# A change to a kernel

A Trainium2 kernel in Tile for eight cores. Each change is traced through the code before it is run; then its result is given, and at the end why.

## The inputs

From the reference program:

~~~python
D_MODEL = 1024
BATCH = 1
SEQ = 512
DEPTH = 1
HEAD_DIM = 64
MIX_WIDTH = D_MODEL
FOX_WIDTH = MIX_WIDTH // 2
SB_WIDTH = MIX_WIDTH - FOX_WIDTH
N_FOX_HEADS = FOX_WIDTH // HEAD_DIM
N_SB_HEADS = SB_WIDTH // HEAD_DIM
IN_PROJ_WIDTH = 3 * FOX_WIDTH + 3 * SB_WIDTH + N_FOX_HEADS
Q_BLOCK = 128
N_MEM = 256
N_XATTN_HEADS = 4
XATTN_HEAD_DIM = D_MODEL // N_XATTN_HEADS
N_GROUPS = 4
EXPERTS_PER_GROUP = 4
N_EXPERTS = N_GROUPS * EXPERTS_PER_GROUP
TOP_K_IN_GROUP = 2
D_FF_EXPERT = D_MODEL // 4
EPS = 1e-6
kernel_name = "hymba_fox_stickbreak_hmoe_layer"
_drawn_inputs = setup_float32
def setup_float32(seed: int = 0) -> dict:
    key = jax.random.key(0)
    ks = jax.random.split(key, 24)
    f32 = jnp.float32
    nrm = lambda k, shape, scale: jax.random.normal(k, shape, f32) * scale
    gain = lambda k, shape: 1.0 + 0.02 * jax.random.normal(k, shape, f32)
    L = DEPTH
    return {
        "x": jax.random.normal(ks[0], (BATCH, SEQ, D_MODEL), f32),
        "mem": jax.random.normal(ks[1], (BATCH, N_MEM, D_MODEL), f32),
        "norm_mix": gain(ks[2], (L, D_MODEL)),
        "w_in": nrm(ks[3], (L, D_MODEL, IN_PROJ_WIDTH), D_MODEL ** -0.5),
        "b_forget": 3.0 + 0.5 * jax.random.normal(ks[4], (L, N_FOX_HEADS), f32),
        "norm_fox_out": gain(ks[5], (L, FOX_WIDTH)),
        "norm_sb_out": gain(ks[6], (L, SB_WIDTH)),
        "w_out": nrm(ks[7], (L, MIX_WIDTH, D_MODEL), MIX_WIDTH ** -0.5),
        "norm_xattn": gain(ks[8], (L, D_MODEL)),
        "norm_mem": gain(ks[9], (L, D_MODEL)),
        "w_xq": nrm(ks[10], (L, D_MODEL, D_MODEL), D_MODEL ** -0.5),
        "w_xkv": nrm(ks[11], (L, D_MODEL, 2 * D_MODEL), D_MODEL ** -0.5),
        "w_xo": nrm(ks[12], (L, D_MODEL, D_MODEL), D_MODEL ** -0.5),
        "norm_ffn": gain(ks[13], (L, D_MODEL)),
        "w_router_group": nrm(ks[14], (L, D_MODEL, N_GROUPS), D_MODEL ** -0.5),
        "b_router_group": nrm(ks[15], (L, N_GROUPS), 0.01),
        "w_router_expert": nrm(ks[16], (L, D_MODEL, N_EXPERTS), D_MODEL ** -0.5),
        "b_router_expert": nrm(ks[17], (L, N_EXPERTS), 0.01),
        "w_exp_gate": nrm(ks[18], (L, N_EXPERTS, D_MODEL, D_FF_EXPERT), D_MODEL ** -0.5),
        "w_exp_up": nrm(ks[19], (L, N_EXPERTS, D_MODEL, D_FF_EXPERT), D_MODEL ** -0.5),
        "w_exp_down": nrm(ks[20], (L, N_EXPERTS, D_FF_EXPERT, D_MODEL), D_FF_EXPERT ** -0.5),
        "norm_final": gain(ks[21], (D_MODEL,)),
    }
def setup_float32(seed=0):
    import zlib
    import numpy as np
    out = dict(_drawn_inputs(seed))
    spreads = {}
    factors = {'norm_fox_out': 3.122,
     'norm_sb_out': 3.081,
     'norm_xattn': 8.0,
     'norm_mem': 8.0,
     'norm_ffn': 2.87,
     'b_router_group': 64.0,
     'b_router_expert': 6.866,
     'norm_final': 7.56}
    for name, (base, spread) in spreads.items():
        noise = np.random.default_rng([zlib.crc32(name.encode()), seed]).standard_normal(out[name].shape)
        drawn = base * np.exp(spread * noise) if base else spread * noise
        out[name] = __import__('jax').numpy.asarray(drawn.astype(out[name].dtype))
    for name, factor in factors.items():
        out[name] = (out[name] * factor).astype(out[name].dtype)
    return out
def setup_inputs():
    return {k: jnp.asarray(v).astype(jnp.bfloat16) for k, v in setup_float32(0).items()}
~~~

## The kernel

This version passes the check below. Parts that the changes do not touch are left out, as marked.

~~~python
import contextlib
import numpy as np
import ml_dtypes
import concourse.bass as bass
import concourse.tile as tile
from concourse import mybir
BF = mybir.dt.bfloat16
H16 = mybir.dt.float16
F32 = mybir.dt.float32
FR = mybir.dt.float32r
ACT = mybir.ActivationFunctionType
ALU = mybir.AluOpType
AX = mybir.AxisListType
GROUPS = [list(range(8))]
ALL8 = ("core_a", "core_b", "hbm")
PAIRS = ("core_b", "hbm", "core_a")
EPS = 1e-6
NEG = -1e30
def input_shard_spec():
    return {
        "mem": (None, ALL8, None),
        "b_forget": (None, ALL8),
        "w_xo": (None, ("core_a", "core_b"), None),
        "w_exp_gate": (None, PAIRS, None, None),
        "w_exp_up": (None, PAIRS, None, None),
        "w_exp_down": (None, PAIRS, None, None),
    }
def _tables():
    i = np.arange(128)
    r, c = i[:, None], i[None, :]
    ident = (r == c).astype(np.float32)
    mask_qk = np.where(c > r, NEG, 0.0)
    mask_kq = np.where(r > c, NEG, 0.0)
    mask_sb = np.where(r >= c, NEG, 0.0)
    ones = np.ones((128, 128))
    blk = (r // 64 == c // 64).astype(np.float32)
    tb = np.concatenate([mask_qk, mask_kq, mask_sb, ones, blk], axis=1)
    triu = np.where(r <= c, 1.0, 0.0)
    ntri = np.where(r >= c, -1.0, 0.0)
    tf = np.concatenate([triu, ntri, -ones, ones], axis=1)
    bf = ml_dtypes.bfloat16
    upto = (r <= c)[:64, :64].astype(np.float32)
    slot = np.ones((64, 1)) * (1 + np.arange(64))[None, :]
    ts = np.concatenate([upto, slot], axis=1)
    fold = (r // 2 == c // 2).astype(np.float32)
    return ident.astype(bf), ident.astype(np.float32), tb.astype(bf), tf.astype(np.float32), ts.astype(bf), fold
def kernel(tc, ins, outs):
    nc = tc.nc
    out = outs[0]
    V, S, T, P, Y = nc.vector, nc.scalar, nc.tensor, nc.gpsimd, nc.sync
    idb_d, idf_d, tb_d, tf_d, ts_d, fold_d = (nc.inline_tensor(a, name=n) for a, n in zip(
        _tables(), ("idb_const", "idf_const", "tb_const", "tf_const", "ts_const", "fold_const")))
    ET = mybir.EngineType
    es = contextlib.ExitStack()
    with es:
        cp_ = es.enter_context(tc.sbuf_pool(name="const", bufs=1))
        wp = es.enter_context(tc.sbuf_pool(name="work", bufs=1))
        ps = es.enter_context(tc.psum_pool(name="ps", bufs=8))
        def sb(shape, dt, name, tag=None):
            return wp.tile(shape, dt, name=name, tag=tag or name)
        def cb_(shape, dt, name):
            return cp_.tile(shape, dt, name=name)
        def bank(name, shape=None, dt=F32):
            return ps.tile(shape or [128, 512], dt, name=name, tag="bank")
        @contextlib.contextmanager
        def collective(shared_outs, sems):
            with tc.collective(replica_groups=GROUPS, shared_outs=shared_outs, sems=sems) as cc:
                def send(dst, src, sem, repeat=None, rearrange=None):
                    if repeat:
                        inc = cc.remote_dma_broadcast_einops(dst, src, remote_sem=cc.sems[sem], repeat=repeat)
                    else:
                        inc = cc.remote_dma_broadcast_einops(dst, src, remote_sem=cc.sems[sem], rearrange=rearrange)
                    return lambda: cc.wait_inc(cc.sems[sem], inc, acquire=[dst])
                yield cc, send
        def mm(o, l, r, start, stop=True):
            T.matmul(o, lhsT=l, rhs=r, start=start, stop=stop, skip_group_check=True)
        epst = cb_([128, 1], F32, "epst")
        V.memset(epst[:], EPS)
        def rstd(dst, src, n, name):
            t = sb(list(dst.shape), F32, f"rstd_{name}")
            S.activation(t[:], src, ACT.Ln, scale=1.0 / n, bias=epst[0:dst.shape[0], :])
            S.activation(dst, t[:], ACT.Exp, scale=-0.5)
        LNEXP = "natural_log_exp_and_others"
        es.enter_context(tc.manual_schedule(engines={ET.PE, ET.Activation, ET.DVE, ET.SP}))
        mraw = cb_([32, 1024], BF, "mraw")
        Y.dma_start(out=mraw[:], in_=ins["mem"][0])
        xraw = sb([128, 4, 1024], BF, "xraw")
        for i in range(4):
            Y.dma_start(out=xraw[:, i, :], in_=ins["x"][0, i * 128:(i + 1) * 128, :])
        idb = cb_([128, 128], BF, "idb")
        S.dma_start(out=idb[:], in_=idb_d[:, :])
        ident = idb[:]
        gst0 = cb_([16, 128], BF, "gst0")
        for i, n in enumerate(["norm_mix", "norm_mem"]):
            S.dma_start(out=gst0[i * 8:(i + 1) * 8, :], in_=ins[n][0].rearrange("(k p) -> k p", p=128))
        idf = cb_([128, 128], F32, "idf")
        P.dma_start(out=idf[:], in_=idf_d[:, :])
        identF = idf[:]
        identR = idf[:].bitcast(FR)
        S.preload_act_table_set(LNEXP)
        pid = Y.partition_id()
        w_in = ins["w_in"][0].rearrange("(k p) n -> p k n", p=128)
        wraw = sb([128, 8, 385], BF, "wraw")
        for j, base in enumerate((512, 2048, 0, 1536)):
            Y.dma_start(out=wraw[:, :, j * 64:(j + 1) * 64], in_=w_in[:, :, bass.ds(pid * 64 + base, 64)])
        Y.dma_start(out=wraw[:, :, 384:385], in_=w_in[:, :, bass.ds(pid + 3072, 1)], allow_slow_non_contiguous=True)
        tb = cb_([128, 640], BF, "tb")
        Y.dma_start(out=tb[:], in_=tb_d[:, :])
        mask_qk, mask_kq, mask_sb, ones, blk = (tb[:, i * 128:(i + 1) * 128] for i in range(5))
        for j, base in enumerate((1024, 2560)):
            Y.dma_start(out=wraw[:, :, 256 + j * 64:320 + j * 64], in_=w_in[:, :, bass.ds(pid * 64 + base, 64)])
        w_xkv = ins["w_xkv"][0].rearrange("(k p) n -> p k n", p=128)
        wkv = cb_([128, 8, 384], BF, "wkv")
        Y.dma_start(out=wkv[:, :, 0:128], in_=w_xkv[:, :, bass.ds(pid * 128, 128)])
        tf = cb_([128, 512], F32, "tf")
        Y.dma_start(out=tf[:], in_=tf_d[:, :])
        triu, onesR = tf[:, 0:128].bitcast(FR), tf[:, 384:512].bitcast(FR)
        ntri, nones = (tf[:, i * 128:(i + 1) * 128].bitcast(FR) for i in (1, 2))
        xown = cb_([64, 1024], BF, "xown")
        Y.dma_start(out=xown[:], in_=ins["x"][0, bass.ds(pid * 64, 64), :])
        Y.dma_start(out=wkv[:, :, 128:384], in_=w_xkv[:, :, bass.ds((pid // 2) * 256 + 1024, 256)])
        wxo = cb_([128, 2, 1024], BF, "wxo")
        Y.dma_start(out=wxo[:], in_=ins["w_xo"][0].rearrange("(k p) n -> p k n", p=128))
        wout = cb_([128, 8, 1024], BF, "wout")
        def load_wout():
            for h in range(2):
                Y.dma_start(out=wout[h * 64:h * 64 + 64, :, :], in_=ins["w_out"][0, h * 512:h * 512 + 512, :].rearrange("(k p) n -> p k n", p=64))
        gstage = cb_([32, 128], BF, "gstage")
        for i, n in enumerate(["norm_xattn", "norm_ffn"]):
            P.dma_start(out=gstage[i * 8:(i + 1) * 8, :], in_=ins[n][0].rearrange("(k p) -> k p", p=128))
        P.dma_start(out=gstage[16:24, :], in_=ins["norm_final"].rearrange("(k p) -> k p", p=128))
        P.dma_start(out=gstage[24:32, 0:64], in_=ins["norm_fox_out"][0].rearrange("(k p) -> k p", p=64))
        P.dma_start(out=gstage[24:32, 64:128], in_=ins["norm_sb_out"][0].rearrange("(k p) -> k p", p=64))
        bfr = cb_([128, 1], BF, "bfr")
        P.dma_start(out=bfr[:], in_=ins["b_forget"][:, :].to_broadcast([128, 1]))
        va = sb([128, 4, 128], F32, "va")
        vb = sb([128, 4, 128], F32, "vb")
        junk = sb([128, 1024], BF, "junk")
        junk2 = sb([128, 1024], BF, "junk2")
        msq = sb([32, 1024], BF, "msq")
        ssx = sb([128, 4], F32, "ssx")
        ssm = sb([32, 1], F32, "ssm")
        rsm = sb([32, 1], F32, "rsm")
        ms = sb([32, 1024], F32, "ms")
        qxz = sb([128, 8, 128], H16, "qxz")
        wz = cb_([128, 512], BF, "wz")
        V.memset(wz[:], 0.0)
        kk32 = sb([128, 512], F32, "kk")
        kb32 = sb([128, 512], F32, "kb")
        V.memset(kk32[64:128, :], 0.0)
        V.memset(kb32[0:64, :], 0.0)
        kk, kb_ = kk32[:].bitcast(FR), kb32[:].bitcast(FR)
        V.tensor_tensor_reduce(msq[:], mraw[:], mraw[:], 1.0, 0.0, ALU.mult, ALU.add, ssm[:])
        def keep_warm(n):
            warm = bank("warm")
            for _ in range(n):
                mm(warm[:], wz[:, 0:128], wz[:], True)
        keep_warm(9)
        g0p = bank("g0p", [128, 16], BF)
        T.transpose(g0p[:], gst0[:], ident[0:16, 0:16])
        g_mm = cb_([128, 16], F32, "g_mm")
        V.memset(va[:], 1.0)
        V.memset(vb[:], 0.0)
# ... lines 164 to 168 left out
        S.activation(junk[:], xraw[:, 3, :], ACT.Square, accum_out=ssx[:, 3:4])
        uT = sb([128, 8, 512], FR, "uT", "big16")
        tps = [bank(f"tp{b}", [128, 2, 512], BF) for b in range(4)]
        def x_transposes(i):
            for k in range(8):
                T.transpose(tps[k // 2][:, k % 2, i * 128:(i + 1) * 128], xraw[:, i, k * 128:(k + 1) * 128], ident)
# ... lines 175 to 178 left out
        keep_warm(3)
        V.tensor_tensor_reduce(junk2[:], xraw[:, 2, :], xraw[:, 2, :], 1.0, 0.0, ALU.mult, ALU.add, ssx[:, 2:3])
        V.tensor_scalar(ms[:], mraw[:], rsm[:], None, op0=ALU.mult)
        mtp = bank("mtp", [128, 8, 32])
        for k in range(8):
            T.transpose(mtp[:, k, :], ms[:, k * 128:(k + 1) * 128], identF[0:32, 0:32])
        rsx = sb([128, 4], F32, "rsx")
        rsxh = sb([128, 2, 4], BF, "rsxh")
        def evict(k):
            S.activation(uT[:, k, :], tps[k // 2][:, k % 2, :], ACT.Copy, scale=g_mix[:, k:k + 1])
            V.tensor_scalar(uT[:, 4 + k, :], tps[2 + k // 2][:, k % 2, :], g_mix[:, 4 + k:5 + k], None, op0=ALU.mult)
        evict(0)
        rstd(rsx[:], ssx[:], 1024, "x")
        evict(1)
        V.tensor_copy(rsxh[:, 0], rsx[:])
        V.tensor_tensor(rsxh[:, 1], rsx[:], rsxh[:, 0], op=ALU.subtract)
        evict(2)
        evict(3)
        m32 = sb([128, 8, 32], F32, "m32")
        V.tensor_tensor(m32[:], mtp[:], g_mem.unsqueeze(2).to_broadcast([128, 8, 32]), op=ALU.mult)
        wf = sb([128, 8, 385], FR, "wf", "w12")
        for j in range(4):
            P.tensor_copy(wf[:, :, j * 64:(j + 1) * 64], wraw[:, :, j * 64:(j + 1) * 64])
        P.tensor_copy(wf[:, :, 384:385], wraw[:, :, 384:385])
        P.tensor_copy(wf[:, :, 256:384], wraw[:, :, 256:384])
        P.memset(qxz[:], 0.0)
        mhl = sb([128, 8, 2, 32], H16, "mhl")
        P.tensor_copy(mhl[:, :, 0, :], m32[:])
        P.tensor_tensor(mhl[:, :, 1, :], m32[:], mhl[:, :, 0, :], op=ALU.subtract)
        mnT = sb([128, 8, 8, 2, 32], H16, "mnT", "t8a")
        mnTv = mnT[:].rearrange("p r k h t -> p r (k h t)")
        with collective([mnTv], 1) as (cc, send):
            send(mnTv, mhl[:].rearrange("p k h t -> p (k h t)"), 0, repeat="R p f -> S p R f")()
        half = P.partition_id() % 2
        mnh = sb([128, 8, 128], H16, "mnh")
        P.tensor_copy(mnh[:].rearrange("p k (r t) -> p k r t", r=4),
                      mnT[:, bass.ds(half * 4, 4), :, 0, :].rearrange("p r k t -> p k r t"))
        KO = (0, 4, 1, 5, 2, 6, 3, 7)
        def proj(p, c0, c1, n0=0, n1=8):
            for n_ in range(n0, n1):
                k = KO[n_]
                mm(p, wf[:, k, c0:c1], uT[:, k, :], n_ == 0, n_ == 7)
        qq = sb([128, 512], FR, "qq")
        vT = sb([128, 512], FR, "vT")
        fz = sb([128, 4], FR, "fz")
        fzx = sb([128, 4], FR, "fzx")
        V.memset(fzx[:].bitcast(F32), 0.0)
        pk, pq = bank("pk"), bank("pq")
        rsp = bank("rsp")
        proj(pk[:], 0, 128, 0, 4)
        for t in range(2):
            for i in range(4):
                mm(rsp[:, i * 128:(i + 1) * 128], rsxh[:, t, i:i + 1].to_broadcast([128, 128]), ident, t == 0 and i == 0)
        proj(pk[:], 0, 128, 4, 8)
        proj(pq[:], 128, 256)
        rsb = sb([128, 512], F32, "rsb")
        S.copy(rsb[:], rsp[:])
        S.preload_act_table(ACT.Softplus)
        V.scalar_tensor_tensor(kb_[64:128, :], pk[64:128, :], 0.125, rsb[64:128, :], ALU.mult, ALU.mult)
        V.scalar_tensor_tensor(kk[0:64, :], pk[0:64, :], 0.125, rsb[0:64, :], ALU.mult, ALU.mult)
        bneg = sb([128, 1], F32, "bneg")
        V.tensor_scalar(bneg[:], bfr[:], -1.0, None, op0=ALU.mult)
        V.tensor_tensor(qq[:], pq[:], rsb[:], op=ALU.mult)
        V.tensor_copy(wout[0:1, 0, 0:1], qq[0:1, 0:1])
        load_wout()
        pf_ = bank("pf_", [1, 512])
        proj(pf_[:], 384, 385)
        frow = sb([1, 512], F32, "frow")
        S.copy(frow[:], pf_[:])
        z0, z1, z2 = bank("z0"), bank("z1"), bank("z2")
        zt = [z0[:, 0:512], z1[:, 0:384], z2[:, 0:256], z1[:, 384:512]]
        spz = sb([128, 1280], FR, "spz")
        off = [0, 512, 896, 1152]
        spv = [spz[:, off[i]:off[i] + 512 - 128 * i] for i in range(4)]
        def z_mm(kb):
            mm(zt[kb], kb_[:, kb * 128:(kb + 1) * 128], qq[:, kb * 128:512], kb != 3)
            mm(zt[kb][:, 0:128], ident, mask_sb, False)
        z_mm(0)
        z_mm(1)
        z_mm(3)
        fps = bank("fps", [128, 4])
        for i in range(4):
            T.transpose(fps[:, i:i + 1], frow[:, i * 128:(i + 1) * 128], identF[0:1, 0:1])
        z_mm(2)
        V.tensor_tensor(fz[:], fps[:], rsx[:], op=ALU.mult)
        S.activation(fz[:], fz[:], ACT.Softplus, scale=-1.0, bias=bneg[:])
        S.activation(spv[0], zt[0], ACT.Softplus)
        for kb in (3, 1, 2):
            S.activation(spv[kb], zt[kb], ACT.Softplus)
        S.preload_act_table_set(LNEXP)
        s1a, s1b, s1c = bank("s1a"), bank("s1b"), bank("s1c")
        s1 = [s1b[:, 384:512], s1c[:, 0:256], s1b[:, 0:384], s1a[:, 0:512]]
        SO = (3, 1, 2, 0)
        for i in SO:
            n = (i + 1) * 128
            mm(s1[i], qq[:, i * 128:n], kk[:, 0:n], i != 0)
        for i in SO:
            mm(s1[i][:, i * 128:(i + 1) * 128], ident, mask_qk, False)
        Kf = sb([128, 8, 2, 256], H16, "Kf", "xraw")
        og = sb([128, 8, 64], F32, "og")
        VWf = sb([128, 8, 2, 512], H16, "VWf", "big16")
        Kfv = Kf[:].rearrange("p r h f -> p r (h f)")
        VWfv = VWf[:].rearrange("p r h f -> p r (h f)")
        col_b = collective([Kfv, og[:], VWfv], 3)
        cc, send = col_b.__enter__()
        mx = sb([128, 4], F32, "mx")
        nm = sb([128, 4], BF, "nm")
        pc = bank("pc", [128, 4])
        mm(pc[:], triu, fz[:], True)
        V.tensor_copy(fzx[:, 1:2], fz[:, 0:1])
        for i in (2, 3):
            V.tensor_tensor(fzx[:, i:i + 1], fzx[:, i - 1:i], fz[:, i - 1:i], op=ALU.add)
        mm(pc[:], onesR, fzx[:], False)
        cc_ = sb([128, 4], F32, "cc_")
        V.tensor_copy(cc_[:], pc[:])
        ccd = sb([128, 4, 128], FR, "ccd")
        for j in range(4):
            V.tensor_scalar(ccd[:, j], identF, cc_[:, j:j + 1], None, op0=ALU.mult)
        pv = bank("pv")
        proj(pv[:], 256, 384, 0, 4)
        for i in SO:
            mm(s1[i], onesR, ccd[:, 0:i + 1].rearrange("p j t -> p (j t)"), False)
        proj(pv[:], 256, 384, 4, 8)
        for i in SO:
            V.tensor_reduce(mx[:, i:i + 1], s1[i], axis=AX.X, op=ALU.max)
        V.tensor_scalar(nm[:], mx[:], -1.0, None, op0=ALU.mult)
        V.tensor_tensor(vT[:], pv[:], rsb[:], op=ALU.mult)
        wxq = sb([128, 8, 1024], BF, "wxq")
        def load_wxq(k0, k1):
            Y.dma_start(out=wxq[:, k0:k1], in_=ins["w_xq"][0, k0 * 128:k1 * 128].rearrange("(k p) n -> p k n", p=128))
        V.tensor_copy(wxq[0:1, 0, 0:1], vT[0:1, 0:1])
        for k0 in (0, 2):
            load_wxq(k0, k0 + 2)
        pz = sb([128, 1280], FR, "pz")
        pzv = [pz[:, off[i]:off[i] + 512 - 128 * i] for i in range(4)]
        for kbs in ((3, 1), (2,), (0,)):
            for kb in kbs:
                mm(zt[kb], ntri, spv[kb], False)
                for k2 in range(kb + 1, 4):
                    mm(zt[kb][:, (k2 - kb) * 128:], nones, spv[k2], False)
            for kb in kbs:
                S.activation(pzv[kb], zt[kb], ACT.Exp)
        pf = sb([128, 1280], FR, "pf")
        pfv = [pf[:, off[i]:off[i] + 512 - 128 * i] for i in range(4)]
        s2 = [bank("s2") for _ in range(4)]
        def fox_p(kb):
            n = 512 - 128 * kb
            mm(s2[kb][:, 0:n], kk[:, kb * 128:(kb + 1) * 128], qq[:, kb * 128:512], True)
            mm(s2[kb][:, 0:128], ident, mask_kq, False)
            for i in range(kb, 4):
                mm(s2[kb][:, (i - kb) * 128:(i - kb + 1) * 128], nm[:, i:i + 1].to_broadcast([128, 128]), ident, False)
            S.activation(pfv[kb], s2[kb][:, 0:n], ACT.Exp, bias=cc_[:, kb:kb + 1])
        fox_p(0)
        vtp = bank("vtp", [128, 4, 128])
        for i in range(4):
            mm(vtp[:, i, :], vT[:, i * 128:(i + 1) * 128], identR, i == 0)
        var = va[:].bitcast(FR)
        vbr = vb[:].bitcast(FR)
        V.tensor_copy(vb[:, :, 64:128], vtp[:, :, 64:128])
        V.tensor_copy(va[:, :, 0:64], vtp[:, :, 0:64])
        for kb in range(1, 4):
            fox_p(kb)
        oT = sb([128, 8, 64], F32, "oT")
        oTf = oT[:].rearrange("p a b -> p (a b)")
        po = bank("po")
        pob = bank("pob")
        for kb in range(4):
            mm(pob[:, kb * 128:512], vbr[:, kb, :], pzv[kb], kb == 0)
        V.tensor_copy(oTf[64:128, :], pob[64:128, :])
        for kb in range(4):
            mm(po[:, kb * 128:512], var[:, kb, :], pfv[kb], kb == 0)
        rden = sb([64, 512], F32, "rden")
        halves = (slice(0, 256), slice(256, 512))
        for cs in halves:
            S.activation(rden[:, cs], po[64:128, cs], ACT.Ln)
        for cs in halves:
            S.activation(rden[:, cs], rden[:, cs], ACT.Exp, scale=-1.0)
            V.tensor_tensor(oTf[0:64, cs], po[0:64, cs], rden[:, cs], op=ALU.mult)
        wait_o = send(og[:], oT[:], 1, rearrange="R p S t -> S p R t")
        V.tensor_copy(wxq[0:1, 4, 0:1], oTf[0:1, 511:512])
        for k0 in (4, 6):
            load_wxq(k0, k0 + 2)
        wait_o()
        hb = [bank("ha", [128, 4, 64]), bank("hb", [128, 4, 64])]
        def hc(c):
            return hb[c // 4][:, c % 4, :]
        for c in range(8):
            mm(hc(c), xown[:, c * 128:(c + 1) * 128], ident[0:64, 0:64], c % 4 == 0)
        gps = bank("gps", [128, 32], BF)
        G = cb_([128, 32], F32, "G")
        T.transpose(gps[:], gstage[:], ident[0:32, 0:32])
        V.tensor_copy(G[:], gps[:])
        g_xat, g_ffn, g_fin, g_o = (G[:, i * 8:(i + 1) * 8] for i in range(4))
        pvt = bank("pvt", [128, 2, 128])
        for d in range(2):
            for k in range(8):
                mm(pvt[:, d, :], wkv[:, k, 128 + d * 128:256 + d * 128], mnh[:, k, :], d == 0 and k == 0)
        vt = sb([128, 2, 128], H16, "vt")
        V.tensor_copy(vt[:], pvt[:])
        pkm = bank("pkm", [128, 256])
        n_mm = 0
        for k in range(8):
            for t in range(2):
                mm(pkm[:], wkv[:, k, 0:128], mnT[:, :, k, t, :], n_mm == 0)
                n_mm += 1
        khl = sb([128, 2, 256], H16, "khl")
        osq = sb([128, 8, 64], BF, "osq", "rsb")
        S.activation(osq[:, 0:4], og[:, 0:4], ACT.Square)
        V.tensor_tensor(osq[:, 4:8], og[:, 4:8], og[:, 4:8], op=ALU.mult)
        V.tensor_copy(khl[:, 0, :], pkm[:])
        V.tensor_tensor(khl[:, 1, :], pkm[:], khl[:, 0, :], op=ALU.subtract)
        wait_k = send(Kfv, khl[:].rearrange("p h f -> p (h f)"), 0, repeat="R p f -> S p R f")
        wait_k()
        t1 = sb([128, 8, 64], F32, "t1", "kk")
        P.tensor_tensor(t1[:], og[:], g_o.unsqueeze(2).to_broadcast([128, 8, 64]), op=ALU.mult)
        pso = bank("pso", [128, 64])
        for r in range(8):
            mm(pso[:], blk, osq[:, r, :], r == 0)
        rso = sb([128, 64], F32, "rso")
        rstd(rso[:], pso[:], 512, "o")
        vw = sb([128, 2, 512], H16, "vw")
        for j in range(2):
            pvw = bank("pvw")
            for d in range(2):
                mm(pvw[:], vt[:, d, :], wxo[:, d, j * 512:(j + 1) * 512], d == 0)
            S.copy(vw[:, j, :], pvw[:])
        wait_v = send(VWfv, vw[:].rearrange("p h f -> p (h f)"), 2, repeat="R p f -> S p R f")
        wait_v()
        col_b.__exit__(None, None, None)
        wr = cb_([128, 8, 20], BF, "wr")
        rb = cb_([64, 20], BF, "rb")
        wg = cb_([128, 2, 8, 256], BF, "wg")
        wu = cb_([128, 2, 8, 256], BF, "wu")
        wd = cb_([128, 2, 2, 1024], BF, "wd")
        rsob = rso[:].unsqueeze(1).to_broadcast([128, 8, 64])
        onh = sb([128, 8, 64], H16, "onh")
        onl = sb([128, 8, 64], H16, "onl")
        on32 = sb([128, 8, 64], F32, "on32", "qq")
        for kh in (slice(0, 4), slice(4, 8)):
            V.tensor_tensor(onh[:, kh], t1[:, kh], rsob[:, kh], op=ALU.mult)
        P.tensor_tensor(on32[:], t1[:], rsob, op=ALU.mult)
        V.tensor_tensor(onl[:], on32[:], onh[:], op=ALU.subtract)
        V.tensor_copy(wr[0:1, 0, 0:1], onh[0:1, 0, 0:1])
        Y.dma_start(out=wr[:, :, 0:4], in_=ins["w_router_group"][0].rearrange("(k p) n -> p k n", p=128), allow_slow_non_contiguous=True)
        Y.dma_start(out=wr[:, :, 4:20], in_=ins["w_router_expert"][0].rearrange("(k p) n -> p k n", p=128), allow_slow_non_contiguous=True)
        Y.dma_start(out=rb[:, 0:4], in_=ins["b_router_group"][:, :].to_broadcast([64, 4]))
        Y.dma_start(out=rb[:, 4:20], in_=ins["b_router_expert"][:, :].to_broadcast([64, 16]))
        ts = cb_([64, 128], BF, "ts")
        upto, slotno = ts[:, 0:64], ts[:, 64:128]
        Y.dma_start(out=ts[:], in_=ts_d[:, :])
        fold = sb([128, 128], F32, "fold", "junk2")
        Y.dma_start(out=fold[:], in_=fold_d[:, :])
        gfb_ = sb([128, 512], BF, "gfb", "junk")
        for dh in range(2):
            Y.dma_start(out=gfb_[dh::2, :],
                        in_=ins["norm_final"][dh * 512:(dh + 1) * 512].unsqueeze(0).to_broadcast([64, 512]))
        def load_gu(e):
            Y.dma_start(out=wg[:, e], in_=ins["w_exp_gate"][0, e].rearrange("(k p) n -> p k n", p=128))
            Y.dma_start(out=wu[:, e], in_=ins["w_exp_up"][0, e].rearrange("(k p) n -> p k n", p=128))
        load_gu(0)
        def out_mm(a, k0, k1):
            for c in range(8):
                for k in range(k0, k1):
                    mm(hc(c), wout[:, k, c * 128:(c + 1) * 128], a[:, k, :], False)
        out_mm(onh, 0, 4)
        out_mm(onh, 4, 8)
        out_mm(onl, 0, 8)
        hx32 = sb([128, 8, 64], F32, "hx32", "vT")
        hxh = sb([128, 8, 64], H16, "hxh")
        hxl = sb([128, 8, 64], H16, "hxl")
        sq2 = sb([128, 8, 64], BF, "sq2")
        for b in range(2):
            sl = slice(4 * b, 4 * b + 4)
            gxb = g_xat[:, sl].unsqueeze(2).to_broadcast([128, 4, 64])
            V.tensor_tensor(hxh[:, sl, :], hb[b][:], gxb, op=ALU.mult)
            V.tensor_tensor(hx32[:, sl, :], hb[b][:], gxb, op=ALU.mult)
            S.activation(sq2[:, sl, :], hb[b][:], ACT.Square)
            V.tensor_tensor(hxl[:, sl, :], hx32[:, sl, :], hxh[:, sl, :], op=ALU.subtract)
        pxq = [bank("pxqa", [128, 4, 64]), bank("pxqb", [128, 4, 64])]
        def xq(half, a, k0, k1, first=False):
            for c in range(4):
                for k in range(k0, k1):
                    cc = 4 * half + c
                    mm(pxq[half][:, c, :], wxq[:, k, cc * 128:(cc + 1) * 128], a[:, k, :], first and c == 0 and k == 0)
        xq(0, hxh, 0, 4, True)
        xq(1, hxh, 0, 4, True)
        xq(0, hxh, 4, 8)
        pss2 = bank("pss2", [128, 64])
        for c in range(8):
            mm(pss2[:], ones, sq2[:, c, :], c == 0, c == 7)
        xq(0, hxl, 0, 8)
        xq(1, hxh, 4, 8)
# ... lines 471 to 477 left out
        qx32 = sb([128, 8, 64], F32, "qx32", "qx32")
        qxl = sb([128, 8, 64], H16, "qxl")
        rs3b = rsx3[:].unsqueeze(1).to_broadcast([128, 4, 64])
        pl = bank("pl", [128, 2, 256])
        plt = [bank("plt0", [128, 2, 2, 64]), bank("plt1", [128, 2, 2, 64])]
        started = [False, False]
        for hf in range(2):
            sl = slice(4 * hf, 4 * hf + 4)
            qz = qxz[:, sl, hf * 64:hf * 64 + 64]
            V.tensor_tensor(qz, pxq[hf][:], rs3b, op=ALU.mult)
            V.tensor_tensor(qx32[:, sl, :], pxq[hf][:], rs3b, op=ALU.mult)
            V.tensor_tensor(qxl[:, sl, :], qx32[:, sl, :], qz, op=ALU.subtract)
            for par in range(2):
                for d in range(2):
                    c = 2 * (2 * hf + par) + d
                    mm(pl[:, par, :], qxz[:, c, :], Kf[:, c, 0, :], hf == 0 and par == 0 and d == 0)
        for hf in range(2):
            for kt, lo in ((0, 0), (1, 0), (0, 1)):
                for par in range(2):
                    for j in range(2):
                        for d in range(2):
                            c = 2 * (2 * hf + par) + d
                            q_ = qxl[:, c, :] if lo else qxz[:, c, hf * 64:hf * 64 + 64]
                            mm(plt[par][:, j, hf, :], Kf[:, c, kt, j * 128:(j + 1) * 128], q_, not started[par])
                            started[par] = True
        xmx = sb([128, 2], F32, "xmx")
        V.tensor_reduce(xmx[:], pl[:], axis=AX.X, op=ALU.max)
        xnm = sb([128, 2], BF, "xnm")
        V.tensor_scalar(xnm[:], xmx[:], -1.0, None, op0=ALU.mult)
        wrf = sb([128, 8, 20], F32, "wrf")
        V.tensor_copy(wrf[:], wr[:])
        pxt = sb([128, 2, 2, 128], H16, "pxt")
        pxn = sb([128, 2, 2, 128], H16, "pxn")
        rxd = sb([128, 2, 128], F32, "rxd")
        for par in range(2):
            for j in range(2):
                mm(plt[par][:, j].rearrange("p a b -> p (a b)"), xnm[:, par:par + 1].to_broadcast([128, 128]), ident, False)
            S.activation(pxt[:, par], plt[par][:].rearrange("p j a b -> p j (a b)"), ACT.Exp)
        pxd = [bank("pxd0", [128, 128]), bank("pxd1", [128, 128])]
        for par in range(2):
            for j in range(2):
                mm(pxd[par][:], ones, pxt[:, par, j, :], j == 0, j == 1)
            S.activation(rxd[:, par], pxd[par][:], ACT.Ln)
            S.activation(rxd[:, par], rxd[:, par], ACT.Exp, scale=-1.0)
            V.tensor_tensor(pxn[:, par], pxt[:, par], rxd[:, par].unsqueeze(1).to_broadcast([128, 2, 128]), op=ALU.mult)
        keep_warm(2)
        def vw_mm(par, half):
            for c in range(4 * half, 4 * half + 4):
                for hf in range(2):
                    for j in range(2):
                        mm(hc(c), VWf[:, 2 * (2 * hf + par) + j, half, (c % 4) * 128:(c % 4) * 128 + 128],
                           pxn[:, par, j, hf * 64:hf * 64 + 64], False)
        vw_mm(0, 0)
        vw_mm(0, 1)
        vw_mm(1, 0)
        vw_mm(1, 1)
        CAP = 32
        ug = sb([128, 2, 8, 4, CAP], BF, "ug", "w12")
        gtall = sb([128, 8, 2 * CAP], BF, "gtall", "pf")
        yrecv = sb([128, 4, 8, 2, CAP], BF, "yrecv", "t8a")
        big = sb([128, 2, 2048], BF, "big", "big16")
        usend = big[:, 0].rearrange("p (h m g k s) -> p h m g k s", h=2, m=2, g=4, k=4)
# ... lines 540 to 542 left out
        gtall2 = second[:, 2048:2048 + 8 * (2 * CAP)].rearrange("p (r f) -> p r f", r=8)
        yrecv2 = sb([128, 4, 8, 2, CAP], BF, "yrecv2", "wraw")
        gsend = sb([128, 2, 4, 2 * CAP], BF, "gsend")
        sgall = sb([128, 4, 8 * CAP], BF, "sgall", "spz")
        hidall = sb([128, 4, 8, CAP], BF, "hidall", "pz")
        ysm = sb([128, 8, 128], BF, "ysm", "t1")
        ofg = sb([128, 8, 512], BF, "ofg", "wxq")
        rsg = sb([128, 8], F32, "rsg")
        flg = sb([128, 8], F32, "flg")
        col_c = collective([t.rearrange(d) for t, d in (
            (ug[:], "p h r k t -> p (h r k t)"), (gtall[:], "p r f -> p (r f)"), (yrecv[:], "p q r c t -> p (q r c t)"),
            (yrecv2[:], "p q r c t -> p (q r c t)"), (ofg[:], "p r d -> p (r d)"))] + [second[:], rsg[:], flg[:]], 11)
        CC, send = col_c.__enter__()
        def batch(sem):
            incs, dsts = [], []
            def send_(dst, src, _, rearrange=None, repeat=None):
                kw = dict(rearrange=rearrange) if rearrange else dict(repeat=repeat)
                incs.append(CC.remote_dma_broadcast_einops(dst, src, remote_sem=CC.sems[sem], **kw))
                dsts.append(dst)
                return lambda: None
            return send_, lambda: CC.wait_inc(CC.sems[sem], sum(incs), acquire=dsts)
# ... lines 564 to 566 left out
        for b in range(2):
            sl = slice(4 * b, 4 * b + 4)
            V.tensor_tensor(h3g[:, sl, :], hb[b][:], g_ffn[:, sl].unsqueeze(2).to_broadcast([128, 4, 64]), op=ALU.mult)
            S.activation(sq3[:, sl, :], hb[b][:], ACT.Square)
        prt = bank("prt", [64, 32])
        for b in range(2):
            for k in range(4 * b, 4 * b + 4):
                mm(prt[:, 0:20], h3g[:, k, :], wrf[:, k, :], k == 0)
            for c in range(4 * b, 4 * b + 4):
                mm(prt[:, 20:21], sq3[:, c, :], ones[:, 0:1], False)
        ptok = [bank("ptok0", [64, 512]), bank("ptok1", [64, 512])]
        for k in range(8):
            T.transpose(ptok[k // 4][:, (k % 4) * 128:(k % 4) * 128 + 128], h3g[:, k, :], identF)
        for b in range(2):
            S.copy(h3[:, :, :, b], hb[b][:])
# ... lines 582 to 600 left out
        def residual(c):
            mm(hq[c], h3[:, c].rearrange("p a b -> p (a b)"), identF, c % 2 == 0)
# ... lines 603 to 605 left out
        def select(t, src):
            V.tensor_tensor(sel[:, t], slotno[:, t * CAP:(t + 1) * CAP].unsqueeze(1).to_broadcast([64, 4, CAP]),
                            src.unsqueeze(2).to_broadcast([64, 4, CAP]), op=ALU.is_equal)
            return sel[:, t].rearrange("p g s -> p (g s)")
# ... lines 610 to 625 left out
        V.tensor_scalar(n1[:], t8[:, 0:1], -1.0, None, op0=ALU.mult)
        def gather(sl, ug, send, mid=None):
            for h in range(2):
                for m in range(2):
                    gu = bank("gu", [128, 4, 4, CAP])
                    for k in range(4):
                        mm(gu[:, k].rearrange("p g s -> p (g s)"), utok[:, (4 * h + k) * 128:(4 * h + k) * 128 + 128], sl, k == 0)
                    (V.tensor_copy if m else S.copy)(usend[:, h, m].rearrange("p g k s -> p k g s"), gu[:])
                if mid and h == 0:
                    mid()
                send(ug[:, h].rearrange("p r k t -> p r (k t)"), usend[:, h].rearrange("p m g k s -> p (m g) (k s)"), h,
                     rearrange="R p S f -> S p R f")()
        fl = sb([1, 1], F32, "fl")
        fli = sb([1, 1], mybir.dt.int32, "fli")
        def longest_list():
            V.tensor_reduce(fl[:], flg[0:1, :], axis=AX.X, op=ALU.max)
            V.tensor_copy(fli[:], fl[:])
# ... lines 643 to 656 left out
        def gate_weights():
# ... lines 658 to 669 left out
            return gib
        def gates(gib, sl, gtall, send):
            pg_ = bank("pg_", [128, 2, 2, 4, CAP])
            for x in range(4):
                mm(pg_[:, x // 2, x % 2].rearrange("p g s -> p (g s)"), gib[:, x:x + 1].to_broadcast([64, 128]), sl, x == 0)
            for m in range(2):
                V.tensor_copy(gsend[:, m, :, 0:2 * CAP].rearrange("p g (e s) -> p e g s", e=2), pg_[:, m])
            send(gtall, gsend[:].rearrange("p m g f -> p (m g) f"), 2, rearrange="R p S f -> S p R f")()
        def sel_spread(t):
            sx = sb([64, 2, 4, 2, CAP], BF, "selx")
            V.memset(sx[:], 0.0)
            for a in range(2):
                V.tensor_copy(sx[:, a, :, a], sel[:, t])
            return sx
        def sel_tokens(sx, name):
            pst = bank("pst", [128, 2, 2, 64], BF)
            for a in range(2):
                for gp in range(2):
                    T.transpose(pst[:, gp, a], sx[:, a, 2 * gp:2 * gp + 2].rearrange("p g a s -> p (g a s)"), ident[0:64, 0:64])
            st = sb([128, 2, 128], BF, name)
            V.tensor_copy(st[:].rearrange("p g (t a) -> p g a t", a=2), pst[:])
            return st
        def ffn_mm(p, w, e, f, h, ug=ug):
            for k in range(4):
                mm(p[:], w[:, e, 4 * h + k, f * 128:(f + 1) * 128], ug[:, h, :, k, :], h == 0 and k == 0, h == 1 and k == 3)
        def silu(e, f, pg):
            sg = sgall[:, 2 * e + f, :].rearrange("p (r s) -> p r s", r=8)
            S.activation(sg, pg[:], ACT.Silu)
        def gated(e, f, pu, gtall=gtall):
            i = 2 * e + f
            sg = sgall[:, i, :].rearrange("p (r s) -> p r s", r=8)
            V.tensor_tensor(sg, sg, gtall[:, :, e * CAP:(e + 1) * CAP], op=ALU.mult)
            V.tensor_tensor(hidall[:, i], pu[:], sg, op=ALU.mult)
        def ffn(e, f, ug=ug, gtall=gtall):
            pg, pu = bank("pg", [128, 8, CAP]), bank("pu", [128, 8, CAP])
            for p, w in ((pg, wg), (pu, wu)):
                for h in range(2):
                    ffn_mm(p, w, e, f, h, ug)
                if w is wg:
                    silu(e, f, pg)
            gated(e, f, pu, gtall)
        def down(q0, n, yr, send):
            pys = [[bank("py", [128, 8, CAP]) for _ in range(2)] for _ in range(n)]
            for i0, i1 in ((0, 3), (3, 4)):
# ... lines 714 to 724 left out
        def slots(q, yr):
            yp = bank("yp", [128, 2, 128])
            for gp in range(2):
                for m in range(2):
                    r = 4 * m + 2 * gp
                    mm(yp[:, gp], yr[:, q, r:r + 2].rearrange("p r c t -> p (r c t)"), ident, gp == 0 and m == 0)
            (S.copy if q in (1, 2) else V.tensor_copy)(ysm[:, 2 * q:2 * q + 2], yp[:])
        def scatter(q, st):
            for a in range(2):
                mm(hq[q], st[:, a], ysm[:, 2 * q + a], False)
# ... lines 735 to 780 left out
        def square(b, h, qs):
            cb = slice(qs[0] * 128, qs[-1] * 128 + 128)
            S.activation(sqf[:, cb], h, ACT.Square, accum_out=ssf[:, b:b + 1])
        def final(h, qs):
            cb = slice(qs[0] * 128, qs[-1] * 128 + 128)
            V.tensor_tensor(ofu[:, cb], h, gfb_[:, cb], op=ALU.mult)
            for q in qs:
                incs.append(CC.remote_dma_broadcast_einops(ofv[q], ofu[:, q * 128:(q + 1) * 128], remote_sem=CC.sems[7], repeat="R p f -> S p R f"))
# ... lines 789 to 818 left out
~~~

## The check

Each version is built for the chip and then run in the instruction-level simulator with its race detector on. The run must end, and the outputs must be finite and agree with the reference within bounds. A version can fail by a data race, a semaphore race, a deadlock, NaN or inf, wrong values, a read of memory that it has not written, or a refusal by the build. The simulator fills memory that was never written with NaN and refuses most reads of bytes that still belong to an earlier tile. Tile gives a tile its slot at its first write; tiles of one tag take their slots in the order in which the code first writes them, while other ready work may be reordered; a deadlock over slots is found when the kernel is built. The race detector takes semaphore waits and drains, with what follows from them, as order. Queue order serves between TensorE's matmuls and transposes, except in the row-tile case below; on another engine it does not order a compute instruction's write after an earlier compute instruction's read, whatever the distance. It also counts as data races, when nothing orders them, two engines on one PSUM bank and 32-partition quadrant, reads included; two matmuls from different row tiles of one tiling mode into one bank and quadrant; and two Pool instructions in which different Q7 cores both read or both write the same 16 partitions, the cores being counted from each operand's start partition. A wait on an engine's compute instruction covers its earlier compute instructions. Most reads of SBUF or PSUM bytes last written under another tensor's name are refused, padding included.

## Change 1, to the kernel above

~~~diff
--- before.py
+++ after.py
@@ -37,7 +37,8 @@
     tb = np.concatenate([mask_qk, mask_kq, mask_sb, ones, blk], axis=1)
     triu = np.where(r <= c, 1.0, 0.0)
     ntri = np.where(r >= c, -1.0, 0.0)
-    tf = np.concatenate([triu, ntri, -ones, ones], axis=1)
+    shift = np.where(c == r + 64, 1.0, 0.0)
+    tf = np.concatenate([triu, ntri, -ones, ones, shift], axis=1)
     bf = ml_dtypes.bfloat16
     upto = (r <= c)[:64, :64].astype(np.float32)
     slot = np.ones((64, 1)) * (1 + np.arange(64))[None, :]
@@ -99,11 +100,13 @@
         identR = idf[:].bitcast(FR)
         S.preload_act_table_set(LNEXP)
         pid = Y.partition_id()
+        pidV = V.partition_id()
         w_in = ins["w_in"][0].rearrange("(k p) n -> p k n", p=128)
-        wraw = sb([128, 8, 385], BF, "wraw")
+        wraw = sb([128, 8, 384], BF, "wraw")
+        wfr = sb([128, 8, 8], BF, "wfr")
         for j, base in enumerate((512, 2048, 0, 1536)):
             Y.dma_start(out=wraw[:, :, j * 64:(j + 1) * 64], in_=w_in[:, :, bass.ds(pid * 64 + base, 64)])
-        Y.dma_start(out=wraw[:, :, 384:385], in_=w_in[:, :, bass.ds(pid + 3072, 1)], allow_slow_non_contiguous=True)
+        Y.dma_start(out=wfr[:], in_=w_in[:, :, 3072:3080], allow_slow_non_contiguous=True)
         tb = cb_([128, 640], BF, "tb")
         Y.dma_start(out=tb[:], in_=tb_d[:, :])
         mask_qk, mask_kq, mask_sb, ones, blk = (tb[:, i * 128:(i + 1) * 128] for i in range(5))
@@ -112,15 +115,16 @@
         w_xkv = ins["w_xkv"][0].rearrange("(k p) n -> p k n", p=128)
         wkv = cb_([128, 8, 384], BF, "wkv")
         Y.dma_start(out=wkv[:, :, 0:128], in_=w_xkv[:, :, bass.ds(pid * 128, 128)])
-        tf = cb_([128, 512], F32, "tf")
+        tf = cb_([128, 640], F32, "tf")
         Y.dma_start(out=tf[:], in_=tf_d[:, :])
         triu, onesR = tf[:, 0:128].bitcast(FR), tf[:, 384:512].bitcast(FR)
         ntri, nones = (tf[:, i * 128:(i + 1) * 128].bitcast(FR) for i in (1, 2))
         xown = cb_([64, 1024], BF, "xown")
-        Y.dma_start(out=xown[:], in_=ins["x"][0, bass.ds(pid * 64, 64), :])
-        Y.dma_start(out=wkv[:, :, 128:384], in_=w_xkv[:, :, bass.ds((pid // 2) * 256 + 1024, 256)])
         wxo = cb_([128, 2, 1024], BF, "wxo")
-        Y.dma_start(out=wxo[:], in_=ins["w_xo"][0].rearrange("(k p) n -> p k n", p=128))
+        def load_late():
+            Y.dma_start(out=xown[:], in_=ins["x"][0, bass.ds(pid * 64, 64), :])
+            Y.dma_start(out=wkv[:, :, 128:384], in_=w_xkv[:, :, bass.ds((pid // 2) * 256 + 1024, 256)])
+            Y.dma_start(out=wxo[:], in_=ins["w_xo"][0].rearrange("(k p) n -> p k n", p=128))
         wout = cb_([128, 8, 1024], BF, "wout")
         def load_wout():
             for h in range(2):
@@ -194,21 +198,29 @@
         V.tensor_tensor(rsxh[:, 1], rsx[:], rsxh[:, 0], op=ALU.subtract)
         evict(2)
         evict(3)
+        uTo = sb([128, 8, 64], FR, "uTo")
+        V.tensor_copy(uTo[:], uT[:, :, bass.ds(pidV * 64, 64)])
         m32 = sb([128, 8, 32], F32, "m32")
         V.tensor_tensor(m32[:], mtp[:], g_mem.unsqueeze(2).to_broadcast([128, 8, 32]), op=ALU.mult)
-        wf = sb([128, 8, 385], FR, "wf", "w12")
+        wf = sb([128, 8, 384], FR, "wf", "w12")
+        wff = sb([128, 8, 8], FR, "wff")
         for j in range(4):
             P.tensor_copy(wf[:, :, j * 64:(j + 1) * 64], wraw[:, :, j * 64:(j + 1) * 64])
-        P.tensor_copy(wf[:, :, 384:385], wraw[:, :, 384:385])
+        P.tensor_copy(wff[:], wfr[:])
+        mhl = sb([128, 8, 2, 32], H16, "mhl")
+        P.tensor_copy(mhl[:, :, 0, :], m32[:])
+        mnT = sb([128, 8, 8, 2, 32], H16, "mnT", "t8a")
+        mnTv = mnT[:].rearrange("p r k h t -> p r (k h t)")
+        fsend = sb([64, 8], F32, "fsend")
+        frecv = sb([64, 8], F32, "frecv")
+        with collective([mnTv, frecv[:]], 2) as (cc, send):
+            wait_f = send(frecv[:].unsqueeze(2), fsend[:].unsqueeze(2), 1, rearrange="R p S f -> S p R f")
+            P.tensor_tensor(mhl[:, :, 1, :], m32[:], mhl[:, :, 0, :], op=ALU.subtract)
+            wait_m = send(mnTv, mhl[:].rearrange("p k h t -> p (k h t)"), 0, repeat="R p f -> S p R f")
+            wait_f()
+            wait_m()
         P.tensor_copy(wf[:, :, 256:384], wraw[:, :, 256:384])
         P.memset(qxz[:], 0.0)
-        mhl = sb([128, 8, 2, 32], H16, "mhl")
-        P.tensor_copy(mhl[:, :, 0, :], m32[:])
-        P.tensor_tensor(mhl[:, :, 1, :], m32[:], mhl[:, :, 0, :], op=ALU.subtract)
-        mnT = sb([128, 8, 8, 2, 32], H16, "mnT", "t8a")
-        mnTv = mnT[:].rearrange("p r k h t -> p r (k h t)")
-        with collective([mnTv], 1) as (cc, send):
-            send(mnTv, mhl[:].rearrange("p k h t -> p (k h t)"), 0, repeat="R p f -> S p R f")()
         half = P.partition_id() % 2
         mnh = sb([128, 8, 128], H16, "mnh")
         P.tensor_copy(mnh[:].rearrange("p k (r t) -> p k r t", r=4),
@@ -230,6 +242,10 @@
             for i in range(4):
                 mm(rsp[:, i * 128:(i + 1) * 128], rsxh[:, t, i:i + 1].to_broadcast([128, 128]), ident, t == 0 and i == 0)
         proj(pk[:], 0, 128, 4, 8)
+        pfo = bank("pfo", [64, 8])
+        for k in KO:
+            mm(pfo[:], uTo[:, k, :], wff[:, k, :], k == 0)
+        V.tensor_copy(fsend[:], pfo[:])
         proj(pq[:], 128, 256)
         rsb = sb([128, 512], F32, "rsb")
         S.copy(rsb[:], rsp[:])
@@ -238,13 +254,21 @@
         V.scalar_tensor_tensor(kk[0:64, :], pk[0:64, :], 0.125, rsb[0:64, :], ALU.mult, ALU.mult)
         bneg = sb([128, 1], F32, "bneg")
         V.tensor_scalar(bneg[:], bfr[:], -1.0, None, op0=ALU.mult)
+        V.tensor_copy(xown[0:1, 0:1], kk[0:1, 0:1].bitcast(F32))
+        load_late()
+        fps = bank("fps", [128, 4])
+        mm(fps[:], identF[0:64, :], frecv[:, 0:8:2], True)
+        mm(fps[:], tf[0:64, 512:640], frecv[:, 1:8:2], False)
         V.tensor_tensor(qq[:], pq[:], rsb[:], op=ALU.mult)
         V.tensor_copy(wout[0:1, 0, 0:1], qq[0:1, 0:1])
         load_wout()
-        pf_ = bank("pf_", [1, 512])
-        proj(pf_[:], 384, 385)
-        frow = sb([1, 512], F32, "frow")
-        S.copy(frow[:], pf_[:])
+        V.tensor_tensor(fz[:], fps[:], rsx[:], op=ALU.mult)
+        S.activation(fz[:], fz[:], ACT.Softplus, scale=-1.0, bias=bneg[:])
+        V.tensor_copy(fzx[:, 1:2], fz[:, 0:1])
+        for i in (2, 3):
+            V.tensor_tensor(fzx[:, i:i + 1], fzx[:, i - 1:i], fz[:, i - 1:i], op=ALU.add)
+        pv = bank("pv")
+        proj(pv[:], 256, 384, 0, 4)
         z0, z1, z2 = bank("z0"), bank("z1"), bank("z2")
         zt = [z0[:, 0:512], z1[:, 0:384], z2[:, 0:256], z1[:, 384:512]]
         spz = sb([128, 1280], FR, "spz")
@@ -253,15 +277,11 @@
         def z_mm(kb):
             mm(zt[kb], kb_[:, kb * 128:(kb + 1) * 128], qq[:, kb * 128:512], kb != 3)
             mm(zt[kb][:, 0:128], ident, mask_sb, False)
-        z_mm(0)
-        z_mm(1)
-        z_mm(3)
-        fps = bank("fps", [128, 4])
-        for i in range(4):
-            T.transpose(fps[:, i:i + 1], frow[:, i * 128:(i + 1) * 128], identF[0:1, 0:1])
-        z_mm(2)
-        V.tensor_tensor(fz[:], fps[:], rsx[:], op=ALU.mult)
-        S.activation(fz[:], fz[:], ACT.Softplus, scale=-1.0, bias=bneg[:])
+        for kb in (0, 1, 3, 2):
+            z_mm(kb)
+        pc = bank("pc", [128, 4])
+        mm(pc[:], triu, fz[:], True)
+        mm(pc[:], onesR, fzx[:], False)
         S.activation(spv[0], zt[0], ACT.Softplus)
         for kb in (3, 1, 2):
             S.activation(spv[kb], zt[kb], ACT.Softplus)
@@ -283,19 +303,11 @@
         cc, send = col_b.__enter__()
         mx = sb([128, 4], F32, "mx")
         nm = sb([128, 4], BF, "nm")
-        pc = bank("pc", [128, 4])
-        mm(pc[:], triu, fz[:], True)
-        V.tensor_copy(fzx[:, 1:2], fz[:, 0:1])
-        for i in (2, 3):
-            V.tensor_tensor(fzx[:, i:i + 1], fzx[:, i - 1:i], fz[:, i - 1:i], op=ALU.add)
-        mm(pc[:], onesR, fzx[:], False)
         cc_ = sb([128, 4], F32, "cc_")
         V.tensor_copy(cc_[:], pc[:])
         ccd = sb([128, 4, 128], FR, "ccd")
         for j in range(4):
             V.tensor_scalar(ccd[:, j], identF, cc_[:, j:j + 1], None, op0=ALU.mult)
-        pv = bank("pv")
-        proj(pv[:], 256, 384, 0, 4)
         for i in SO:
             mm(s1[i], onesR, ccd[:, 0:i + 1].rearrange("p j t -> p (j t)"), False)
         proj(pv[:], 256, 384, 4, 8)
~~~

### Trace

1. The diff, hunk by hunk.
   - `_tables`: `shift` is added, so `tf` has 640 columns.
   - Loads: `pidV`; `wraw` becomes 384 wide; new `wfr` [128,8,8]. The one-column load is replaced by columns 3072:3080.
   - `tf` tile becomes [128,640]; the `xown`, `wkv[:, :, 128:384]` and `wxo` loads move into `load_late`.
   - New `uTo` [128,8,64], copied by DVE at a register offset; `wf` becomes 384 wide; new `wff`.
   - New `fsend`, `frecv` [64,8] F32. The first collective gets two shared outputs and two semaphores, with a send of `fsend` on semaphore 1.
   - New bank `pfo` [64,8] and its copy into `fsend`, placed after `proj(pk[:], 0, 128, 4, 8)`.
   - A one-element write to `xown`, then `load_late()`. `fps` is made by two matmuls; `pf_`, `frow` and the transposes go.
   - `fz` moves ahead of the z banks; `fzx`, the first half of `pv` and `pc` move ahead of the s1 banks.

2. Shapes of `tf`. Five 128-column blocks give 640, matching tile and DMA. Slices 0:128, 128:256, 256:384 and 384:512 keep their meaning, and 512:640 is `shift`. This closes by the count.

3. Forget weights. `w_in` width is 3·512+3·512+8 = 3080, so 3072:3080 holds eight heads in bounds. `wff` is written by Pool from `wfr` after the DMA. No printed read of column 384 remains, since `proj(pf_[:], 384, 385)` is removed.

4. Does `uTo` get its own core's tokens? `uT[:, :, bass.ds(pidV * 64, 64)]` gives core 0 columns 0:64, core 3 columns 192:256 and core 7 columns 448:512. `evict(0)` to `evict(3)` write k = 0..7 before it in the code. The written dtype is FR, as `uT` is. This closes.

5. `pfo`. Each matmul has K=128, M=64, N=8. `KO` starts at 0, so `k == 0` clears the bits on the first matmul and the other seven accumulate. The output is 32 bytes per partition in one bank, and DVE, which may read PSUM, evacuates it. This closes.

6. `fps` index map. The send has `R p S f -> S p R f`: core R sends column S to core S, which stores it at column R. `frecv[t, R]` is therefore token 64R+t of head S. Even columns 0,2,4,6 go through `identF[0:64, :]` to partitions 0..63. Odd ones go through `shift`, with `c == r + 64`, to partitions 64..127. Column i is block i, as `fz` needs. Operands are F32 on both sides, K=64. The arithmetic is right, provided `frecv` holds real data.

7. Who writes `fsend` before its first read? The tile is made by `fsend = sb([64, 8], F32, "fsend")`. The next line that uses it is
   `wait_f = send(frecv[:].unsqueeze(2), fsend[:].unsqueeze(2), 1, rearrange="R p S f -> S p R f")`.
   Inside `send`, `cc.remote_dma_broadcast_einops(dst, src, ...)` is called at once; only `wait_inc` is deferred by the lambda. So the read of `fsend` is traced here. The only printed write is `V.tensor_copy(fsend[:], pfo[:])`, after `proj(pk[:], 0, 128, 4, 8)`, which stands after the collective has closed.

8. Can the later write still be ordered before the read? Dependencies follow the access history in traced order. At the send, the history of `fsend` is empty, so there is no read-after-write edge. The later copy gets a write-after-read edge, the reverse of what is meant. Manual scheduling of PE, ACT, DVE and SP keeps the DVE copy where it is written. Pool is outside that list, but being scheduled otherwise adds no edge from the copy to the send. No semaphore wait on DVE stands between them, and the printed code has no manual dependency.
   The same holds on every core and does not depend on speed. `fsend` has its own tag, so no earlier tile of that name filled the bytes, and it is not among the left-out lines' possible writers, since no lines between its creation and the send are left out.

9. Could waiting hide it? If the send ran with what is there, it would read 64×8 words that were never written. `wait_f()` would be met by eight arrivals of such bytes, and `fps`, then `fz` and `cc_` would take them. The slot for `fsend` is given only at its first write, which is also traced after the read. The suspicion stands: the read precedes any write.

10. Remaining places. Would the intended order hang? `pfo` needs `uTo`, `wff` and, through PE order, `wf[:, :, 0:128]`; DVE produces `uTo` and Pool the other two ahead of the collective, and only columns 256:384 come after, used by `pv` later than `fps`. No cycle appears there.

11. PSUM slots. At the peak, `z0`, `z1`, `z2`, `pv`, `pc`, `s1a`, `s1b`, `s1c` are live: eight of eight. `pfo` ends at its copy and `fps` at the DVE multiply before them; `pk`, `pq` and `rsp` end earlier too. `pc` is first written before the s1 banks. This closes on count.

12. `fz` order. DVE writes it, ACT applies Softplus after the preloaded table, DVE builds `fzx`, and PE reads both for `pc`. `fzx` column 0 stays zero from the memset. `load_late` follows a DVE write into `xown`; the rows are overwritten by the DMA, and the first printed reads of `xown` and of `wkv` columns 128:384 come after the `og` wait. These close.

13. SBUF growth is about 2.9 KiB per partition: 2048 for `uTo`, 512 for `tf`, 256 for `wff`, 128 for `wfr`, 64 for the exchange pair, less the shrinkage. The total cannot be formed with lines left out.

14. Weighing. The certain fault is step 7: the remote send takes `fsend` before anything has written it, on every schedule. NaN downstream would be a consequence of the same read. The forecast is a failure as a read of never-written memory.

Verdict before the run: it reads memory that it has not written, or goes out of bounds (chance of passing: 4 in 100).

### Result

The version read memory that it had not written, or went out of bounds.

~~~text
concourse.bass_interp.WorkerFailure: Worker process crashed during simulation: 1 (exit code 1)
Worker 1 raised RuntimeError: Attempt to read data for sbuf tensor fsend_272 (id: 47) accessed memory that's uninitialized
~~~

## Why change 1 failed

Another version passed the same check. Against the failing version (the hunks that bear on the fault; 3 others are left out):

~~~diff
--- before.py
+++ after.py
@@ -211,20 +211,6 @@
         P.tensor_copy(mhl[:, :, 0, :], m32[:])
         mnT = sb([128, 8, 8, 2, 32], H16, "mnT", "t8a")
         mnTv = mnT[:].rearrange("p r k h t -> p r (k h t)")
-        fsend = sb([64, 8], F32, "fsend")
-        frecv = sb([64, 8], F32, "frecv")
-        with collective([mnTv, frecv[:]], 2) as (cc, send):
-            wait_f = send(frecv[:].unsqueeze(2), fsend[:].unsqueeze(2), 1, rearrange="R p S f -> S p R f")
-            P.tensor_tensor(mhl[:, :, 1, :], m32[:], mhl[:, :, 0, :], op=ALU.subtract)
-            wait_m = send(mnTv, mhl[:].rearrange("p k h t -> p (k h t)"), 0, repeat="R p f -> S p R f")
-            wait_f()
-            wait_m()
-        P.tensor_copy(wf[:, :, 256:384], wraw[:, :, 256:384])
-        P.memset(qxz[:], 0.0)
-        half = P.partition_id() % 2
-        mnh = sb([128, 8, 128], H16, "mnh")
-        P.tensor_copy(mnh[:].rearrange("p k (r t) -> p k r t", r=4),
-                      mnT[:, bass.ds(half * 4, 4), :, 0, :].rearrange("p r k t -> p k r t"))
         KO = (0, 4, 1, 5, 2, 6, 3, 7)
         def proj(p, c0, c1, n0=0, n1=8):
             for n_ in range(n0, n1):
@@ -245,7 +231,21 @@
         pfo = bank("pfo", [64, 8])
         for k in KO:
             mm(pfo[:], uTo[:, k, :], wff[:, k, :], k == 0)
+        fsend = sb([64, 8], F32, "fsend")
         V.tensor_copy(fsend[:], pfo[:])
+        frecv = sb([64, 8], F32, "frecv")
+        with collective([mnTv, frecv[:]], 2) as (cc, send):
+            wait_f = send(frecv[:].unsqueeze(2), fsend[:].unsqueeze(2), 1, rearrange="R p S f -> S p R f")
+            P.tensor_tensor(mhl[:, :, 1, :], m32[:], mhl[:, :, 0, :], op=ALU.subtract)
+            wait_m = send(mnTv, mhl[:].rearrange("p k h t -> p (k h t)"), 0, repeat="R p f -> S p R f")
+            wait_f()
+            wait_m()
+        P.tensor_copy(wf[:, :, 256:384], wraw[:, :, 256:384])
+        P.memset(qxz[:], 0.0)
+        half = P.partition_id() % 2
+        mnh = sb([128, 8, 128], H16, "mnh")
+        P.tensor_copy(mnh[:].rearrange("p k (r t) -> p k r t", r=4),
+                      mnT[:, bass.ds(half * 4, 4), :, 0, :].rearrange("p r k t -> p k r t"))
         proj(pq[:], 128, 256)
         rsb = sb([128, 512], F32, "rsb")
         S.copy(rsb[:], rsp[:])
~~~

The rule comes from the check's text and the message: most reads of memory never written are refused, this send's among them, and the message names `fsend`. After `fsend = sb([64, 8], F32, "fsend")`, the next use is the source of `wait_f = send(frecv[:].unsqueeze(2), fsend[:].unsqueeze(2), 1, ...)`. Inside `send`, `cc.remote_dma_broadcast_einops` is called at once; only `wait_inc` is deferred, and it declares a count for later uses of `frecv` without delaying the read of `fsend`.

The only write, `V.tensor_copy(fsend[:], pfo[:])`, is traced after the collective and after `proj(pk[:], 0, 128, 4, 8)`. Tile takes dependencies from access history, so the send has no producer to wait for, and the copy can only be ordered behind the read. Worker 1 stopped on that read.

The repair leaves the copy where it is and moves the tiles, the collective and the Pool lines after it down, so that `V.tensor_copy(fsend[:], pfo[:])` stands before the `with collective(...)` block. The send then gets its read-after-write edge. That cures the fault.

A chip would be harmed too, by the code, though it was not run: whatever bytes lay there would reach every core's `frecv`, then `fps`, `fz` and the decay sums.

The trace in hindsight. The forecast was right, and for the right cause. Step 7 decided it; step 8 excluded an edge from the later copy.

Step 13 is false: "SBUF growth is about 2.9 KiB per partition". The additions are 2048+512+256+128+64 = 3008 bytes, but removing `frow` frees 2048, `wf` 32 and `wraw` 16, so unpadded net growth is 912 bytes.

Step 9 is false in "`wait_f()` would be met by eight arrivals": it executes nothing; later reads of `frecv`, the `fps` matmuls, wait for 16, two from each of eight senders.

The result settles the doubt in step 8: nothing ordered the copy first. The total in step 13 rested on left-out lines, as it says.

To carry over. When an exchange is moved earlier in a Tile kernel, or a source is added to one, check that the source's write stands above the `send` line in the code; a `wait_inc` declared after the send does not order that read.
